# A change to a kernel

A Trainium2 kernel in raw Bass. Each change is traced through the code before it is run; then its result is given, and at the end why.

## The inputs

From the reference program:

~~~python
D_MODEL = 1024
BATCH = 1
SEQ = 256
DEPTH = 2
DEC_BATCH = 8
DEC_SEQ = 4
PAST_LEN = 256
PAGE_SIZE = 128
HEAD_DIM = 64
H_A = 8
H_B = 8
KV_B = 2
G_B = H_B // KV_B
H_IDX = 8
D_IDX = 64
MOBA_BLOCK = 256
MOBA_TOPK = 3
DSA_TOPK = 256
NUM_BUCKETS = 32
MAX_DISTANCE = 128
D_CONV = D_MODEL
CONV_W = 3
N_GROUPS = 4
EXPERTS_PER_GROUP = 8
N_EXPERTS = N_GROUPS * EXPERTS_PER_GROUP
EXPERT_TOPK = 2
D_EXPERT = D_MODEL // 2
EXPERT_ROWS = 128
MOBA_Q_CHUNK = 32
DSA_Q_CHUNK = 128
LN_EPS = 1e-5
N_ATTN_LAYERS = (DEPTH + 1) // 2
N_CONV_LAYERS = DEPTH // 2
ATTN_COLS = (H_A * HEAD_DIM, H_A * HEAD_DIM, H_A * HEAD_DIM,
             H_B * HEAD_DIM, KV_B * HEAD_DIM, KV_B * HEAD_DIM,
             H_IDX * D_IDX, D_IDX, H_IDX)
ATTN_SPLITS = tuple(int(s) for s in np.cumsum(ATTN_COLS)[:-1])
ATTN_IN = sum(ATTN_COLS)
ATTN_OUT = (H_A + H_B) * HEAD_DIM
kernel_name = 'hybrid_moba_dsa_shortconv_hmoe_step'
F32 = jnp.float32
~~~

The reference program's inputs, by name, type and shape:

~~~text
x_prompt: float32 [1, 256, 1024]
x_sample: float32 [8, 4, 1024]
cache_k_a: float32 [1, 20, 128, 8, 64]
cache_v_a: float32 [1, 20, 128, 8, 64]
cache_k_b: float32 [1, 20, 128, 2, 64]
cache_v_b: float32 [1, 20, 128, 2, 64]
cache_k_idx: float32 [1, 20, 128, 64]
state_conv: float32 [1, 8, 2, 1024]
page_table: int32 [8, 2]
rel_bias: float32 [32, 16]
w_attn_in: float32 [1, 1024, 2888]
w_attn_out: float32 [1, 1024, 1024]
w_conv_in: float32 [1, 1024, 3072]
conv_w: float32 [1, 3, 1024]
w_conv_out: float32 [1, 1024, 1024]
w_router_group: float32 [2, 1024, 4]
b_router_group: float32 [2, 4]
w_router_expert: float32 [2, 1024, 32]
b_router_expert: float32 [2, 32]
w_exp_gate: float32 [2, 32, 1024, 512]
w_exp_up: float32 [2, 32, 1024, 512]
w_exp_down: float32 [2, 32, 512, 1024]
ln_g: float32 [2, 2, 1024]
ln_b: float32 [2, 2, 1024]
~~~

## The kernel

This version passes the check below. Parts that the changes do not touch are left out, as marked.

~~~python
import math
from contextlib import ExitStack
import numpy as np
import concourse.bass as bass
from concourse import mybir
F32 = mybir.dt.float32
I32 = mybir.dt.int32
U32 = mybir.dt.uint32
ALU = mybir.AluOpType
ACT = mybir.ActivationFunctionType
AX = mybir.AxisListType
D = 1024
DC = D // 128
SEQ = 256
DEC_B, DEC_T = 8, 4
NS = DEC_B * DEC_T
NTOK = SEQ + NS
TILES = [(0, 128), (128, 128), (256, NS)]
STEPS = (0, 2, 1)
# ... lines 20 to 22 left out
PAST, PAGE = 256, 128
N_PAGES = PAST // PAGE
NK_S = PAST + DEC_T
HD, HA, HB, KVB, HI = 64, 8, 8, 2, 8
HEADS = HA + HB
# ... lines 28 to 35 left out
NE, NG, EPG, FE = 32, 4, 8, 512
# ... lines 37 to 42 left out
W_BLOCKS = [(2304, 512), (2816, 72), (0, 512), (512, 512), (1024, 512), (1536, 512), (2048, 256)]
QA, KA, QB, KB, QI, KI, KBS = 0, 4, 8, 12, 13, 17, 18
PROJ = ([(0, 128 * c, 128, QI + c, None, None) for c in range(4)]
# ... lines 46 to 51 left out
P_KI, P_IDX, P_VA, P_KB, P_END = 5, 8, 18, 24, 27
P_MOBA = 19
PROJ_END = [sum(1 for p in PROJ if p[0] <= k) for k in range(len(W_BLOCKS))]
C_ID, C_TRI, C_ONE, C_IOTA, C_STAY = 0, 128, 256, 384, 512
# ... lines 56 to 86 left out
def build_in(nc, t, ctx):
    def sem(name):
        return ctx.enter_context(nc.semaphore(name))
    TOTAL = 53200
    mem = ctx.enter_context(nc.sbuf_tensor("mem", [128, TOTAL], F32))
    def region(lo, hi):
        at = [lo]
        def take(*dims):
            n = int(np.prod(dims))
            a = mem[:, at[0]:at[0] + n]
            at[0] += n + n % 2
            assert at[0] <= hi, (lo, hi, at[0])
            names = "abcd"[:len(dims)]
            if len(dims) > 1:
                sizes = {x: d for x, d in zip(names[:-1], dims)}
                a = a.rearrange("p (" + " ".join(names) + ") -> p " + " ".join(names), **sizes)
            return a
        return take
    SLOT = 3 * DC * FE
    S0 = TOTAL - 3 * SLOT
    WORK = 9552
    common = region(0, WORK)
    CST = common(C_STAY)
# ... lines 110 to 120 stand in the diff
    HOTS = common(9 * NE)
    HOT, HOTK = HOTS[:, 0:3 * NE].rearrange("p (i e) -> p i e", i=3), HOTS[:, 3 * NE:9 * NE].rearrange("p (i e) -> p i e", i=6)
    LG, PEN, RANKT = common(NG + NE), common(NG), common(2, NE)
    STATS, MV, VE, RSTD = common(12), common(3, 2), common(3), common(3)
    LSUM, LMEAN, LSQ = common(3), common(3), common(3)
    XT_BANKS, LG_BANKS, RK_BANKS = (5, 6), (0, 4, 2), (7, 1, 3)
    ID, TRI, ONE = CST[:, C_ID:C_ID + 128], CST[:, C_TRI:C_TRI + 128], CST[:, C_ONE:C_ONE + 128]
    IOTA, IOTA_PAIR = CST[:, C_IOTA:C_IOTA + NE], CST[:, C_IOTA:C_IOTA + 2 * CAP]
# ... lines 129 to 132 left out
    slot0 = region(S0, S0 + SLOT)
    WOUT, V, KTOK = slot0(DC, D), slot0(3, 648), slot0(3, 704)
    att = region(S0 + SLOT, TOTAL)
    WIN = [att(DC, 512) for _ in range(3)]
    att_rest = region(S0 + 2 * SLOT, TOTAL)
# ... lines 138 to 152 stand in the diff
    SBIAS, SMASK, PS4, SCS = work(2, NK_S), work(NK_S), work(4, NK_S), work(NK_S + PADS_S)
    AC = work(C_END - C_STAY)
# ... lines 155 to 160 stand in the diff
    moe = region(WORK, S0)
    HID, HT, YP, OHP = moe(2, FE), moe(2, FC, CAP), moe(NYP, D), moe(2, 3, 2 * CAP)
    XROW = moe(2, D)
# ... lines 164 to 166 left out
    XT2 = XT.rearrange("p c n -> p (c n)")
# ... lines 168 to 176 left out
    SCW = X[NS:NS + 19, 2, :]
    LNR = [X[64 + 32 * p:65 + 32 * p, 2, :] for p in range(2)]
    bank = [ctx.enter_context(nc.psum_tensor(f"bank{i}", [128, 512], F32)) for i in range(8)]
    SHIFTS = 16
# ... lines 181 to 190 left out
    ld_const, ld_x, ld_small, ld_rb, ld_ln, ld_pt, ld_wout = (sem("ld_" + n) for n in ("const", "x", "small", "rb", "ln", "pt", "wout"))
    ld_win = [sem(f"ld_win{k}") for k in range(3)]
    st_rows, st_out, st_tab, ld_bias, ld_state = (sem(n) for n in ("st_rows", "st_out", "st_tab", "ld_bias", "ld_state"))
    dve_own = sem("dve_own")
    rb_set, tab_psum, tab_sb = (sem(n) for n in ("rb_set", "tab_psum", "tab_sb"))
    xT_psum, xT_evac, proj_psum, proj_evac = (sem(n) for n in ("xT_psum", "xT_evac", "proj_psum", "proj_evac"))
    ktok_psum, ktok_evac = sem("ktok_psum"), sem("ktok_evac")
    idx_psum, idx_relu, idx_acc, sel_ready, comb_ready = (sem(n) for n in ("idx_psum", "idx_relu", "idx_acc", "sel_ready", "comb_ready"))
    att_S, att_scored, att_exp, att_p, att_T, att_Tevac, att_O, att_Oevac = (
        sem("att_" + n) for n in ("S", "scored", "exp", "p", "T", "Tevac", "O", "Oevac"))
    ld_k = [sem(f"ld_k{k}") for k in range(3)]
    ld_v, ld_v_pool = sem("ld_v"), sem("ld_v_pool")
    kt_psum, kt_evac, k_new, q_zero, q_cut, smp_S, smp_Sevac, smp_relu = (
        sem(n) for n in ("kt_psum", "kt_evac", "k_new", "q_zero", "q_cut", "smp_S", "smp_Sevac", "smp_relu"))
# ... lines 205 to 207 left out
    op_psum, ln_part, ln_stat, ln_rstd, ln_done = (sem(n) for n in ("op_psum", "ln_part", "ln_stat", "ln_rstd", "ln_done"))
# ... lines 209 to 218 left out
    ix_used, oht_ready, cmb_psum = sem("ix_used"), sem("oht_ready"), sem("cmb_psum")
    x_alpha, y_used, pe_passed, pool_passed = sem("x_alpha"), sem("y_used"), sem("pe_passed"), sem("pool_passed")
# ... lines 221 to 226 left out
        def link(ins):
            n[0] += 1
            ins.then_inc(own, 1)
            eng.wait_ge(own, n[0])
        return link
    def wait(eng, s, value):
        if isinstance(value, int) and value <= 0:
            return
        eng.wait_ge(s, value)
# ... lines 236 to 241 left out
        before = sum(1 for e in range(layer * NE) if slot_of(0, e) == slot_of(layer, u))
# ... lines 243 to 247 left out
    SUM_BANKS = {0: (3, 5), 1: (7, 1)}
# ... lines 249 to 251 left out
    def sums(layer, pair, j):
        return 3 * (NPAIR * layer + pair) + j + 1
    LN_STEPS = (20, 21, 22, 23)
    NPAIR = NE // 2
# ... lines 256 to 259 left out
    AHEAD, NP, NSB = 4, 5, 2
# ... lines 261 to 269 left out
    k_caches = [(t["cache_k_a"].rearrange(pages), 0, 512), (t["cache_k_b"].rearrange(pages), 512, 128),
                (t["cache_k_idx"].rearrange("l p t d -> (l p) t d"), 640, 64)]
    v_caches = [(t["cache_v_a"].rearrange(pages), 0, 512), (t["cache_v_b"].rearrange(pages), 512, 128)]
    n_phys = k_caches[0][0].shape[0]
    def load_batch(eng, b, caches, buf, done):
        for pg in range(N_PAGES):
            page = eng.value_load(PGT[0:1, b * N_PAGES + pg:b * N_PAGES + pg + 1].bitcast(I32), min_val=0, max_val=n_phys - 1)
            for cache, lo, n in caches:
                eng.dma_start(buf[:, pg, lo:lo + n], cache[page]).then_inc(done, 16)
# ... lines 279 to 283 left out
    def _(sp):
        w_in = t["w_attn_in"][0].rearrange("(c p) n -> p c n", p=128)
        sp.dma_start(CST, t["consts"][:, 0:C_STAY]).then_inc(ld_const, 16)
        sp.dma_start(X[:, 0:2, :], t["x_prompt"][0].rearrange("(t p) d -> p t d", p=128)).then_inc(ld_x, 16)
        sp.dma_start(X[0:NS, 2, :], t["x_sample"].rearrange("b t d -> (b t) d")).then_inc(ld_x, 16)
        for k, (lo, n) in enumerate(W_BLOCKS):
            if k >= 3:
                sp.wait_ge(proj_psum, PROJ_END[k - 3])
# ... lines 292 to 295 left out
        def load_ln(k):
            sp.dma_start(LNP[:, 0, :], t["ln_g"][k // 2, k % 2].partition_broadcast(128)).then_inc(ld_ln, 16)
            sp.dma_start(LNP[:, 1, :], t["ln_b"][k // 2, k % 2].partition_broadcast(128)).then_inc(ld_ln, 16)
# ... lines 299 to 314 stand in the diff
        sp.dma_start(t["new_k_idx_prompt"].rearrange("l b t d -> (l b t) d").rearrange(tiled, p=128), KTOK[:, 0:2, 640:704]).then_inc(st_rows, 16)
# ... lines 316 to 325 stand in the diff
            load_batch(sp, b, v_caches, VRAW[b], ld_v)
        sp.wait_ge(att_Oevac, HEADS // 2)
        for b in range(4, 6):
            load_batch(sp, b, v_caches, VRAW[b], ld_v)
# ... lines 330 to 356 left out
        def experts(layer):
            base = NE * layer
# ... lines 359 to 364 stand in the diff
                    load_gate_up(layer, e + 1)
                load_down(layer, e)
            s = more[layer]
            full = sp.value_load(FLAG[0:1, layer:layer + 1].bitcast(I32), min_val=0, max_val=1)
            with sp.If(full > 0):
# ... lines 370 to 378 left out
                for j in range(6):
                    i = STEPS[j // 2]
                    lo, n = TILES[i]
                    sp.dma_start(YG[0:n, j, :], token_rows(yrows_d[layer], j % 2, lo, n)).then_inc(s["yl"], 16)
# ... lines 383 to 388 stand in the diff
        load_expert(0, 1)
        sp.wait_ge(op_psum, 3)
        experts(0)
        w_cv = t["w_conv_in"][0].rearrange("(c p) n -> p c n", p=128)
        def load_conv(half, parts=range(3)):
            for part in parts:
                lo = part * D + half * 512
# ... lines 396 to 424 left out
    def _(pool):
# ... lines 426 to 434 left out
        nc.gpsimd.tensor_scalar(TOKF[:, :, 0], TOKI[:, 0, :, 0].bitcast(I32), float(-2 * NTOK), None, ALU.add).then_inc(zero_set, 1)
# ... lines 436 to 440 left out
        for a in range(128 // SHIFTS):
            rows = slice(SHIFTS * a, SHIFTS * (a + 1))
            pool.dma_start(BM[rows], skew(DIST0 - 128 - SHIFTS * a, [[pitch - 1, SHIFTS], [TABLE_W, 17], [1, 256]])).then_inc(ld_bias, 16)
        for q in range(4):
            for g in range(2):
                pool.dma_start(SBIAS[32 * q:32 * q + 32, g, :],
                               skew(DIST0 - PAST + 8 * g * TABLE_W, [[TABLE_W, 8], [pitch - 1, 4], [1, NK_S]])).then_inc(ld_bias, 16)
        pool.dma_start(SMASK[0:NS, :], skew(DIST0 - PAST + 16 * TABLE_W, [[0, 8], [pitch - 1, 4], [1, NK_S]])).then_inc(ld_bias, 16)
        for layer in range(DEPTH):
# ... lines 450 to 455 left out
        def combine_mask(u):
            h, qt = HA + u // 2, u % 2
# ... lines 458 to 461 left out
            wait(pool, att_scored, 2 * HA + u - 3)
            nc.gpsimd.tensor_tensor(COMB[:, u % 4, 0:n], BM[:, h, 256 - n:256] if qt == 0 else BM[:, h, 0:n],
# ... lines 464 to 484 stand in the diff
            load_batch(pool, v, v_caches, VRAW[v], ld_v_pool)
        def rstd(k):
            for j, i in enumerate(STEPS):
                n = TILES[i][1]
                pool.wait_ge(ln_stat, 3 * k + j + 1)
                nc.gpsimd.tensor_tensor(RSTD[0:n, i:i + 1], VE[0:n, i:i + 1], NEGH[0:n], ALU.pow).then_inc(ln_rstd, 1)
        def experts(layer):
# ... lines 492 to 497 left out
            def gather(q):
                Q = NPAIR * layer + q
                pool.wait_ge(ix_ready, Q + 1)
                wait(pool, xg_T, 2 * (Q - 1))
# ... lines 502 to 510 left out
            with pool.If(full > 0):
                pool.wait_ge(xg_T, 2 * NPAIR * (layer + 1))
# ... lines 513 to 550 left out
    def _(act):
        def copy(out, in_):
            return nc.scalar.copy(out, in_)
# ... lines 554 to 565 left out
        def route(layer):
            for j, i in enumerate(STEPS):
                lo, rows = TILES[i]
# ... lines 569 to 573 left out
                nc.scalar.activation(L8[0:n, 0:NG], L8[0:n, 0:NG], ACT.Exp, bias=GT[0:n, 0:1],
                                     accum_out=GSUM[0:n, i:i + 1]).then_inc(ro_exp, 1)
# ... lines 576 to 585 left out
        def evac_proj(g):
            _, _, n, chunk, tile, col = PROJ[g]
            act.wait_ge(proj_psum, g + 1)
            src = bank[proj_bank(g)]
# ... lines 590 to 593 left out
            elif chunk is None:
                rows = TILES[tile][1]
# ... lines 596 to 610 left out
        def exps(u):
            n = 128 * (u % 2 + 1)
            act.wait_ge(att_scored, u + 1)
            nc.scalar.activation(PB[:, u % NP, 0:n], PB[:, u % NP, 0:n], ACT.Exp, bias=MX[:, u:u + 1], scale=-1.0,
                                 accum_out=SUM[:, u:u + 1]).then_inc(att_exp, 1)
        def evac_T(u):
            act.wait_ge(att_T, u + 1)
            wait(act, att_O, u - 1)
            copy(PTB[:, u % 2, 0:u % 2 + 1, :], bank[t_bank(u)][:, 0:128 * (u % 2 + 1)].rearrange("p (a b) -> p a b", b=128)).then_inc(att_Tevac, 1)
        def evac_O(c):
            act.wait_ge(att_O, 4 * c + 4)
            y = YA[:, c, :] if c < HA // 2 else YT[:, c, 0:SEQ]
            copy(y, bank[o_bank(4 * c)][:, 0:SEQ]).then_inc(att_Oevac, 1)
        def unit(u):
            evac_T(u)
            if u + AHEAD < 2 * HEADS:
                exps(u + AHEAD)
            if u % 4 == 0 and u > 0:
                evac_O(u // 4 - 1)
# ... lines 630 to 637 left out
        for u in range(AHEAD):
            exps(u)
        for k in range(P_END - P_MOBA):
            evac_proj(P_MOBA + k)
# ... lines 642 to 665 stand in the diff
        for js in ((0, 1), (2, 3)):
            for j in js:
                act.wait_ge(smp_scored, j + 1)
                nc.scalar.activation(PS4[:, j, :], PS4[:, j, :], ACT.Exp, bias=SMX[:, j:j + 1],
                                     accum_out=SSUM[:, j:j + 1]).then_inc(smp_exp, 1)
            for j in js:
                act.wait_ge(smp_T, j + 1)
                copy(PT[:, j, 0:2, :], bank[2 + j % 2][:, 0:256].rearrange("p (a b) -> p a b", b=128))
                copy(PT[0:NS, j, 2, :], bank[2 + j % 2][0:NS, 256:384]).then_inc(smp_Tevac, 1)
# ... lines 675 to 678 left out
        def experts(layer):
            base = NE * layer
            def gathered(q, half):
                Q = base // 2 + q
                act.wait_ge(xg_T, 2 * Q + half + 1)
                wait(act, gu_psum, 2 * Q - 2)
                copy(XGT[q % 2][:, 4 * half:4 * half + 4, :],
                     bank[1 if q == 0 and half == 1 else 0][:, 0:8 * CAP].rearrange("p (c n) -> p c n", c=4)).then_inc(xg_evac, 1)
            def output(e):
                E, k, q = base + e, e % 2, e // 2
                act.wait_ge(dn_psum, E + 1)
                wait(act, cmb_psum, sums(layer, q - 2, 2))
# ... lines 691 to 694 left out
            def norm_row(n):
                act.wait_ge(ln_rows, 4 * layer + n + 1)
                copy(LNP[:, n // 2, 512 * (n % 2):512 * (n % 2) + 512], bank[6][:, :]).then_inc(ln_set, 1)
            def step(e):
                E, k, q = base + e, e % 2, e // 2 + 1
                act.wait_ge(gu_psum, E + 1)
                wait(act, ht_T, E - 1)
# ... lines 702 to 713 left out
            for i, (_, n) in enumerate(TILES):
                nc.scalar.activation(X[0:n, i, :], X[0:n, i, :], ACT.Copy, scale=ALPHA).then_inc(x_alpha, 1)
            for e in range(NE):
                step(e)
# ... lines 718 to 725 stand in the diff
                        act.wait_ge(s["T"], n + 1)
                        copy(XGT[0][:, :, 0:CAP], bank[0][:, 0:DC * CAP].rearrange("p (c n) -> p c n", c=DC)).then_inc(s["Tevac"], 1)
                        act.wait_ge(s["gu"], n + 1)
                        silu(HID[CAP:2 * CAP, 0, :], bank[2][0:CAP, :]).then_inc(s["silu"], 1)
                        act.wait_ge(s["dn"], n + 1)
                        for half in range(2):
                            last = copy(YP[0:CAP, 0, 512 * half:512 * half + 512], bank[6][CAP * half:CAP * half + CAP, :])
                        last.then_inc(s["y"], 1)
                act.wait_ge(s["st"], 16 * n_more)
            with act.Else():
# ... lines 736 to 755 stand in the diff
        evac_xT(2)
        for j in range(DC):
            k = j % 2
            act.wait_ge(cv_psum, 3 * j + 1)
            wait(act, cv_u, j - 1)
            copy(HSB[:, k, :], bank[3 * k][:, 0:NTOK]).then_inc(cv_h, 1)
        act.wait_ge(cv_lT, 1)
        copy(ULT[0:18, 0:512], bank[6][0:18, :])
        copy(ULT[0:18, 512:D], bank[7][0:18, :]).then_inc(cv_lsb, 1)
# ... lines 765 to 768 left out
    def _(dve):
        link = linker(dve, dve_own)
        V_ = nc.vector
# ... lines 772 to 805 left out
        def score(u):
# ... lines 807 to 809 left out
            wait(dve, att_T, u - NP + 1)
            if h < HA:
                bias = BM[:, h, 128:256] if qt == 0 else BM[:, h, :]
            else:
                dve.wait_ge(comb_ready, u - 2 * HA + 1)
                bias = COMB[:, u % 4, 0:n]
            V_.tensor_tensor_reduce(PB[:, u % NP, 0:n], bank[S_BANKS[u % NSB]][:, 0:n], bias, -QK_SCALE, 3e38,
                                    ALU.add, ALU.min, MX[:, u:u + 1]).then_inc(att_scored, 1)
# ... lines 818 to 822 left out
        def weigh_heads():
            dve.wait_ge(w_psum, 1)
            for g in range(2):
                link(V_.tensor_tensor(WVT, bank[3][:, 8 * g:8 * g + 8], HM, ALU.mult))
                link(V_.tensor_reduce(WV[:, g:g + 1], WVT, AX.X, ALU.add))
                V_.tensor_scalar(WM[:, g, :], PAT[:, 32 * g:32 * g + 32], WV[:, g:g + 1], None, ALU.mult).then_inc(w_mat, 1)
# ... lines 829 to 835 stand in the diff
                return QKVT[lo:lo + 64, chunk, SEQ:NTOK].rearrange("p (b q) -> p b q", b=DEC_B)
            V_.tensor_copy(QAS[p:p + 64, c, :, 4 * h:4 * h + 4], cut(p, QA + c))
# ... lines 838 to 844 stand in the diff
            V_.tensor_tensor(PS4[:, 2 + g, :], bank[5][:, 0:NK_S], SBIAS[:, 1, :], ALU.add).then_inc(smp_Sevac, 1)
        for r in range(2 * ROUNDS_P):
            select_prompt(r)
        weigh_heads()
        for u in range(AHEAD):
            score(u)
        for u in range(2 * HEADS):
# ... lines 852 to 862 stand in the diff
        def norm_sample(j):
            g = j % 2
# ... lines 865 to 867 left out
            V_.tensor_tensor(PN[:, j, :].rearrange("p (b q) -> p b q", b=DEC_B),
                             PS4[:, j, PAST:NK_S].unsqueeze(1).to_broadcast([128, DEC_B, DEC_T]),
                             NEW[:, 32 * g:32 * g + 32].rearrange("p (b q) -> p b q", b=DEC_B), ALU.mult).then_inc(smp_p, 1)
# ... lines 871 to 876 left out
        V_.tensor_scalar(SMASK[0:NS, :], SCS[0:NS, 0:NK_S], TAKEN / 2, NEG, ALU.is_ge, ALU.mult).then_inc(sc_mask, 1)
        mask = HM.unsqueeze(2).to_broadcast([128, 8, HD])
        for g in range(2):
            dve.wait_ge(smp_O, g + 1)
            V_.tensor_tensor(OM[:, 0, g, :].rearrange("p (h d) -> p h d", h=HA),
                             bank[4 + g][:, :].rearrange("p (h d) -> p h d", h=HA), mask, ALU.mult).then_inc(smp_cut, 1)
# ... lines 883 to 910 left out
        def mixed(layer, j):
# ... lines 912 to 914 left out
            parts = ([bank[2 * i + half][:, :] for half in range(2)] if n == 128
# ... lines 916 to 970 left out
        def find_rows(layer, q):
            Q = NPAIR * layer + q
            dve.wait_ge(ix_psum, Q + 1)
            found, hit = bank[q if q < 2 else 0][:, 0:4], HITS[:, q:q + 1]
            link(V_.tensor_scalar(hit, found[:, 1:2], -0.5, 1.5, ALU.mult, ALU.add))
            V_.tensor_scalar(IDXG[:, q:q + 1].bitcast(I32), found[:, 0:1], hit, float(2 * NTOK), ALU.mult, ALU.add).then_inc(ix_ready, 1)
            for i, (lo, _) in enumerate(TILES):
                V_.tensor_scalar(TOKS[:, q, i:i + 1], found[:, 0:1], hit, float(2 * NTOK - lo), ALU.mult, ALU.add)
            link(V_.tensor_scalar(GA, found[:, 1:2], -1.0, 2.0, ALU.mult, ALU.add))
            V_.tensor_scalar(GB, found[:, 1:2], 0.5, -0.5, ALU.mult, ALU.add)
            link(V_.tensor_tensor(GA, found[:, 2:3], GA, ALU.mult))
            V_.scalar_tensor_tensor(SLOTG[:, q:q + 1], found[:, 3:4], GB, GA, ALU.mult, ALU.add).then_inc(ix_used, 1)
# ... lines 983 to 1025 left out
        def experts(layer):
# ... lines 1027 to 1047 left out
            with dve.If(full > 0):
# ... lines 1049 to 1056 left out
                for j in range(6):
                    i, k = STEPS[j // 2], j % 2
                    n = TILES[i][1]
                    V_.scalar_tensor_tensor(X[0:n, i, :], YG[0:n, j, :], TOKF[0:n, i, 2 + k:3 + k], X[0:n, i, :],
                                            ALU.mult, ALU.add).then_inc(s["zero"], 1)
# ... lines 1062 to 1064 left out
            for j, i in enumerate(STEPS):
                n = TILES[i][1]
                dve.wait_ge(cmb_psum, sums(layer, NPAIR - 1, j))
                parts = ([bank[b][:, :] for b in SUM_BANKS[i]] if n == 128
                         else [SMALL_SUM[NS * r:NS * r + NS, :] for r in range(4)])
# ... lines 1070 to 1077 stand in the diff
                x = X[0:n, i, :]
                if j == 0:
                    dve.wait_ge(ln_set, 4 * (layer + 1))
                dve.wait_ge(ln_stat, m)
                link(V_.scalar_tensor_tensor(x, x, LMEAN[0:n, i:i + 1], LNP[0:n, 0, :], ALU.add, ALU.mult))
                dve.wait_ge(ln_rstd, m)
                V_.scalar_tensor_tensor(x, x, RSTD[0:n, i:i + 1], LNP[0:n, 1, :], ALU.mult, ALU.add).then_inc(ln_done, 1)
# ... lines 1085 to 1089 left out
        for j in range(DC):
# ... lines 1091 to 1098 left out
            V_.tensor_tensor(us[:, :, 2:6], HSB[:, k, SEQ:NTOK].rearrange("p (b q) -> p b q", b=DEC_B),
                             gate_c[:, SEQ:NTOK].rearrange("p (b q) -> p b q", b=DEC_B), ALU.mult).then_inc(cv_u, 1)
# ... lines 1101 to 1113 left out
    def _(pe):
        mm = nc.tensor.matmul
        def tr(out, in_, n):
            return nc.tensor.transpose(out, in_, ID[0:n, 0:n] if n is not None else ID[CAP:2 * CAP, CAP:2 * CAP])
        def bias_table():
            pe.wait_ge(ld_rb, 32)
            mm(bank[7][0:17, 0:TABLE_W], RB[0:33, :], OH[0:33, :], start=True, stop=True).then_inc(tab_psum, 1)
        def transpose_x(k, steps=range(3)):
            for j in steps:
                i = STEPS[j]
                n = TILES[i][1]
                for half in range(2):
                    m = 6 * k + 2 * j + half
                    wait(pe, xT_evac, m - 1)
                    for c in range(4):
                        last = tr(bank[XT_BANKS[half]][:, 128 * c:128 * c + n], X[0:n, i, 128 * (4 * half + c):128 * (4 * half + c + 1)], n)
                    last.then_inc(xT_psum, 1)
        def idle_products(out, n):
            acc = ACC.rearrange("p a n -> p (a n)")
# ... lines 1133 to 1141 stand in the diff
        pe.wait_ge(ld_x, 32)
        transpose_x(0)
        pe.wait_ge(xT_evac, 6)
        def project_in(g):
            load, lo, n, chunk, tile, _ = PROJ[g]
            if g == 0 or PROJ[g - 1][0] != load:
                pe.wait_ge(ld_win[load % 3], 16 * (load // 3 + 1))
            wait(pe, proj_evac, g - 3 if g < P_MOBA else g - 1)
            w = WIN[load % 3][:, :, lo:lo + n]
            out = bank[proj_bank(g)]
            for c in range(DC):
# ... lines 1153 to 1156 left out
                elif chunk is None:
                    tok, rows = TILES[tile]
# ... lines 1159 to 1161 left out
            last.then_inc(proj_psum, 1)
        def keys_to_tokens(g):
            (lo, n), part = TILES[g // 2], g % 2
            wait(pe, ktok_evac, g - 2)
# ... lines 1166 to 1179 left out
        def scores(u):
            h, qt = u // 2, u % 2
            n, p = 128 * (qt + 1), 64 * (h % 2)
            if h < HA:
                q, k = QA + h // 2, KA + h // 2
            else:
                b = h - HA
                q, k = QB + b // 2, KB if b % 2 == b // (HB // KVB) else KBS
            wait(pe, att_scored, u - NSB + 1)
            mm(bank[S_BANKS[u % NSB]][:, 0:n], QKVT[p:p + 64, q, 128 * qt:128 * qt + 128], QKVT[p:p + 64, k, 0:n],
               start=True, stop=True).then_inc(att_S, 1)
        def transpose_p(u):
            pe.wait_ge(att_p, u + 1)
            wait(pe, att_Tevac, u - 1 if u < 2 * HA else u)
            for kt in range(u % 2 + 1):
                last = tr(bank[t_bank(u)][:, 128 * kt:128 * kt + 128], PB[:, u % NP, 128 * kt:128 * kt + 128], 128)
            last.then_inc(att_T, 1)
        def values(u):
            h, qt = u // 2, u % 2
            pe.wait_ge(att_Tevac, u + 1)
            if u % 4 == 0:
                wait(pe, att_Oevac, u // 4 - 1 if u <= 2 * HA else u // 4)
            col = 64 * h if h < HA else 512 + 64 * ((h - HA) // (HB // KVB))
            out = bank[o_bank(u)][64 * (h % 2):64 * (h % 2) + 64, 128 * qt:128 * qt + 128]
            for kt in range(qt + 1):
                last = mm(out, V[:, kt, col:col + 64], PTB[:, u % 2, kt, :], start=kt == 0, stop=kt == qt)
            last.then_inc(att_O, 1)
        def unit(u):
            if u + AHEAD == 2 * HA:
                pe.wait_ge(proj_evac, P_KB)
            if u + AHEAD < 2 * HEADS:
                scores(u + AHEAD)
            transpose_p(u)
            if u >= 1:
                if u - 1 == 2 * HA:
                    pe.wait_ge(proj_evac, P_END)
                values(u - 1)
        for g in range(P_MOBA):
# ... lines 1218 to 1222 left out
            if g == P_IDX:
                pe.wait_ge(proj_evac, P_KI)
# ... lines 1225 to 1231 left out
        pe.wait_ge(proj_evac, P_VA - 2)
        for u in range(AHEAD):
            scores(u)
        for k in range(P_END - P_MOBA):
            project_in(P_MOBA + k)
            if k == 0:
                pe.wait_ge(proj_evac, P_VA)
# ... lines 1239 to 1241 left out
        def transpose_keys(b, j):
            pe.wait_ge(ld_k[b % 3], 16 * 3 * N_PAGES * (b // 3 + 1))
            wait(pe, kt_evac, 3 * b + j)
            out = bank[KEY_BANK]
            if j < 2:
                for c in range(4):
                    last = tr(out[:, 128 * c:128 * c + 128], KRAW[b % 3][:, j, 128 * c:128 * c + 128], 128)
            else:
                for pg in range(N_PAGES):
# ... lines 1251 to 1288 stand in the diff
                for r in range(4):
                    last = mm(bank[4][NS * r:NS * r + NS, 0:D // 4], feat[:, c, lo:lo + NS],
                              w[:, c, D // 4 * r:D // 4 * (r + 1)], start=c == 0, stop=c == DC - 1)
            last.then_inc(op_psum, 1)
        def project(i, half, feat, w, chunks=range(DC)):
            lo, n = TILES[i]
            for c in chunks:
                rows = YA[:, c, lo:lo + n] if feat is YT and c < 4 and lo < SEQ else feat[:, c, lo:lo + n]
# ... lines 1297 to 1300 left out
        pe.wait_ge(kt_evac, 3 * DEC_B)
# ... lines 1302 to 1311 left out
        def values_sample(mixer, g, lo, n):
            for kt in range(3):
                for r in range(4):
                    rows = slice(32 * r, 32 * r + 32)
# ... lines 1316 to 1356 left out
        def ranks(layer, j):
            pe.wait_ge(ro_hot, 3 * layer + j + 1)
            out, (_, n) = bank[RK_BANKS[j]], TILES[STEPS[j]]
            for q in range(j):
                rows = TILES[STEPS[q]][1]
                mm(out[0:n, 0:NE], ONE[0:rows, 0:n], HOT[0:rows, STEPS[q], :], start=q == 0, stop=False)
            last = mm(out[0:n, 0:NE], TRI[0:n, 0:n], HOT[0:n, STEPS[j], :], start=j == 0, stop=True)
            if j == 2:
                for q in range(3):
                    rows = TILES[STEPS[q]][1]
# ... lines 1367 to 1387 left out
        def experts(layer):
# ... lines 1389 to 1410 left out
            def find_rows(q):
                Q = NPAIR * layer + q
                pe.wait_ge(oh_ready, Q + 1)
                for j, (_, n) in enumerate(TILES):
                    last = mm(bank[q if q < 2 else 0][:, 0:4], OHP[0:n, q % 2, j, :], TOKF[0:n, j, :], start=j == 0, stop=j == 2)
                last.then_inc(ix_psum, 1)
# ... lines 1417 to 1439 left out
            def add_tile(q, i):
# ... lines 1441 to 1449 left out
                last.then_inc(cmb_psum, 1)
            def add_pair(q, tiles):
                pe.wait_ge(oht_ready, NPAIR * layer + q + 1)
# ... lines 1453 to 1455 left out
            def norm_row(n):
# ... lines 1457 to 1459 left out
                mm(bank[6][:, :], ONE[64 + 32 * p:65 + 32 * p, :], LNR[p][:, 512 * half:512 * half + 512],
                   start=True, stop=True).then_inc(ln_rows, 1)
            def step(e):
                E, k, s, v = base + e, e % 2, slot_of(layer, e), e // 2 % 2
                pe.wait_ge(xg_evac, 2 * (base // 2 + e // 2 + 1))
                wait(pe, ht_evac, E if e > 1 else base)
# ... lines 1466 to 1473 stand in the diff
                    gathered(e // 2 + 1, 0)
                if e > 0:
# ... lines 1476 to 1481 stand in the diff
                    add_pair(e // 2 - 1, STEPS[0:2])
                if e >= 3 and e % 2 == 1:
# ... lines 1484 to 1523 left out
        experts(0)
        pe.wait_ge(ld_state, 32)
# ... lines 1526 to 1536 stand in the diff
            half = j // 4
            if j % 4 == 0:
                pe.wait_ge(ld_wc[half], 48)
            wait(pe, cv_z, j - 1)
# ... lines 1541 to 1578 left out
~~~

## The check

Each version is built for the chip and then run in the instruction-level simulator with its race detector on. The run must end, and the outputs must be finite and agree with the reference within bounds. A version can fail by a data race, a semaphore race, a deadlock, NaN or inf, wrong values, a read of memory that it has not written, or a refusal by the build. The simulator fills memory that was never written with NaN and refuses most reads of bytes that still belong to an earlier tile.

## Change 1, to the kernel above

~~~diff
--- before.py
+++ after.py
@@ -110,11 +110,12 @@
     X = common(3, D)
     XT = common(DC, NTOK)
     LNP = common(2, D)
+    KT_LNP = LNP.rearrange("p a d -> p (a d)")[:, 0:6 * NK_S].rearrange("p (c n) -> p c n", c=6)
     WR = common(DEPTH, DC, NG + NE)
     RBI = common(DEPTH, NG + NE)
     SLOTI, SLOTQ, TOKI, IDXC, FLAG = common(6), common(6), common(2, 3, 2), common(2), common(2)
     TOKF, IDXG, HITS, SLOTG, TOKS = common(3, 4), common(NE // 2), common(NE // 2), common(NE // 2), common(NE // 2, 3)
-    GA, GB = common(1), common(1)
+    GA, GB, PSUMS = common(1), common(1), common(4)
     ZERO = common(2 * SLOTS // 128)
     NEGH, L8, GT, GATE, EF, RK, QQ, SLOTF = common(1), common(8), common(6), common(6), common(6), common(6), common(6), common(6)
     TOP8, GIX, EIX, GSUM, RR, DEN = common(8), common(8), common(8), common(3), common(3), common(3)
@@ -138,15 +139,17 @@
     QKVT, BM = att_rest(19, NTOK), att_rest(17, 256)
     PB, COMB = att_rest(5, 256), att_rest(4, 256)
     YT = XT
-    sample = region(S0 + SLOT, S0 + SLOT + 3 * 4096)
-    KRAW = [sample(N_PAGES, 704) for _ in range(2)]
-    KTB = [sample(6, NK_S) for _ in range(2)]
+    in_win = [region(S0 + SLOT + 4096 * k, S0 + SLOT + 4096 * (k + 1)) for k in range(3)]
+    KRAW = [in_win[1](N_PAGES, 704) for _ in range(2)]
+    KTB = [in_win[0](6, NK_S) for _ in range(2)]
+    KTA = [k[:, 0:4, :] for k in KTB] + [XT[:, 0:4, 0:NK_S], KT_LNP[:, 0:4, :]]
     over_bm = region(S0 + 2 * SLOT + 19 * NTOK, TOTAL)
     KRAW.append(over_bm(N_PAGES, 704))
-    VRAW = [sample(N_PAGES, 640) for _ in range(2)] + [over_bm(N_PAGES, 640) for _ in range(4)] + [a[:, :, 0:640] for a in KRAW[0:2]]
-    OM = region(S0 + SLOT + 2 * N_PAGES * 704, S0 + 2 * SLOT)(2, 2, 512)
-    QAS, QBS, QIS, PT = sample(4, DEC_B, 32), sample(DEC_B, 32), sample(DEC_B, 32), sample(4, 3, 128)
-    RIS = [sample(NK_S) for _ in range(2)]
+    VRAW = [in_win[k](N_PAGES, 640) for k in (1, 2)] + [over_bm(N_PAGES, 640) for _ in range(4)] + [a[:, :, 0:640] for a in KRAW[0:2]]
+    OM = region(S0 + SLOT, S0 + SLOT + 2 * 6 * NK_S)(2, 2, 512)
+    QAS, QBS, PT = in_win[2](4, DEC_B, 32), in_win[2](DEC_B, 32), in_win[2](4, 3, 128)
+    QIS = in_win[0](DEC_B, 32)
+    RIS = [in_win[0](NK_S) for _ in range(2)]
     work = region(WORK, S0)
     PTB, SELM, ACC, RELU = work(2, 2, 128), work(2, 256), work(2, 256), work(4, 256)
     YA = RELU
@@ -155,6 +158,8 @@
     TAB, RB = work(TABLE_W), work(17)
     MX, SUM, RIN = work(32), work(32), work(32)
     SMX, SSUM, SRIN, MX8, WVT, WV, WM, PGT, PN = work(4), work(4), work(4), work(8), work(8), work(2), work(2, 32), work(16), work(4, 32)
+    KT2 = work(2, NK_S)
+    KTC = [k[:, 4:6, :] for k in KTB] + [KT2, KT_LNP[:, 4:6, :]]
     REP, PAT, HM, NEW, OH = (AC[:, a - C_STAY:b - C_STAY] for a, b in (
         (C_REP, C_PAT), (C_PAT, C_HM), (C_HM, C_NEW), (C_NEW, C_OH), (C_OH, C_END)))
     NYP = 2
@@ -299,16 +304,20 @@
         def load_ln_rows(k):
             for p, name in enumerate(("ln_g", "ln_b")):
                 sp.dma_start(LNR[p], t[name][k // 2, k % 2].rearrange("(o d) -> o d", o=1)).then_inc(ld_ln, 16)
-        load_ln(0)
+        sp.wait_ge(ld_pt, 16)
+        sp.wait_ge(proj_psum, PROJ_END[4])
+        for b in range(2):
+            load_batch(sp, b, k_caches, KRAW[b], ld_k[b])
+        load_batch(sp, 0, v_caches, VRAW[0], ld_v)
+        sp.wait_ge(proj_psum, PROJ_END[5])
+        load_batch(sp, 1, v_caches, VRAW[1], ld_v)
         sp.wait_ge(proj_evac, len(PROJ))
         sp.dma_start(t["new_v_a_prompt"].rearrange(flat).rearrange(tiled, p=128), V[:, 0:2, 0:512]).then_inc(st_rows, 16)
         sp.dma_start(t["new_v_b_prompt"].rearrange(flat).rearrange(tiled, p=128), V[:, 0:2, 512:640]).then_inc(st_rows, 16)
         sp.dma_start(t["new_v_a_sample"].rearrange(flat), V[0:NS, 2, 0:512]).then_inc(st_rows, 16)
         sp.dma_start(t["new_v_b_sample"].rearrange(flat), V[0:NS, 2, 512:640]).then_inc(st_rows, 16)
-        sp.wait_ge(ld_pt, 16)
-        for b in range(2):
-            load_batch(sp, b, k_caches, KRAW[b], ld_k[b])
-            load_batch(sp, b, v_caches, VRAW[b], ld_v)
+        sp.wait_ge(att_scored, 2 * HA)
+        load_batch(sp, 2, k_caches, KRAW[2], ld_k[2])
         sp.wait_ge(ktok_evac, 6)
         sp.dma_start(t["new_k_a_prompt"].rearrange(flat).rearrange(tiled, p=128), KTOK[:, 0:2, 0:512]).then_inc(st_rows, 16)
         sp.dma_start(t["new_k_b_prompt"].rearrange(flat).rearrange(tiled, p=128), KTOK[:, 0:2, 512:640]).then_inc(st_rows, 16)
@@ -316,10 +325,8 @@
         sp.dma_start(t["new_k_a_sample"].rearrange(flat), KTOK[0:NS, 2, 0:512]).then_inc(st_rows, 16)
         sp.dma_start(t["new_k_b_sample"].rearrange(flat), KTOK[0:NS, 2, 512:640]).then_inc(st_rows, 16)
         sp.dma_start(t["new_k_idx_sample"].rearrange("l b t d -> (l b t) d"), KTOK[0:NS, 2, 640:704]).then_inc(st_rows, 16)
-        for b in range(2, DEC_B):
-            wait(sp, kt_psum, 3 * (b - 2))
-            if b == 2:
-                sp.wait_ge(att_scored, 2 * HA)
+        for b in range(3, DEC_B):
+            sp.wait_ge(kt_psum, 3 * (b - 2))
             load_batch(sp, b, k_caches, KRAW[b % 3], ld_k[b % 3])
         for b in range(6, DEC_B):
             sp.wait_ge(kt_psum, 3 * (b + 1))
@@ -359,6 +366,9 @@
             load_expert(layer, 2)
             sp.wait_ge(ln_done, 6 * layer + 3)
             load_ln_rows(2 * layer + 1)
+            if layer == 0:
+                sp.dma_start(SCW[0:16, :], t["state_conv"].rearrange("l b w d -> (l b w) d")).then_inc(ld_state, 16)
+                sp.dma_start(SCW[16:19, :], t["conv_w"][0]).then_inc(ld_state, 16)
             load_gate_up(layer, 3)
             for e in range(3, NE):
                 if e + 1 < NE:
@@ -383,6 +393,8 @@
                 sp.wait_ge(s["yl"], 96)
             with sp.Else():
                 sp.nop()
+        sp.wait_ge(smp_S, 2)
+        load_ln(0)
         sp.wait_ge(smp_O, 4)
         load_expert(0, 0)
         sp.wait_ge(smp_y, 2)
@@ -464,21 +476,22 @@
                                     SELM[:, qt, 0:n], ALU.add).then_inc(comb_ready, 1)
         def new_keys(b):
             lo = SEQ + DEC_T * b
-            wait(pool, smp_S, b - 1)
-            nc.gpsimd.tensor_copy(KTB[b % 2][:, 0:4, PAST:NK_S], QKVT[:, KA:KA + 4, lo:lo + DEC_T])
-            nc.gpsimd.tensor_copy(KTB[b % 2][:, 4, PAST:NK_S], QKVT[:, KB, lo:lo + DEC_T])
-            nc.gpsimd.tensor_copy(KTB[b % 2][0:64, 5, PAST:NK_S], QKVT[0:64, KI, lo:lo + DEC_T]).then_inc(k_new, 1)
+            wait(pool, smp_S, b // 4)
+            nc.gpsimd.tensor_copy(KTA[b % 4][:, :, PAST:NK_S], QKVT[:, KA:KA + 4, lo:lo + DEC_T])
+            nc.gpsimd.tensor_copy(KTC[b % 4][:, 0, PAST:NK_S], QKVT[:, KB, lo:lo + DEC_T])
+            nc.gpsimd.tensor_copy(KTC[b % 4][0:64, 1, PAST:NK_S], QKVT[0:64, KI, lo:lo + DEC_T]).then_inc(k_new, 1)
         pool.wait_ge(proj_evac, P_KB)
         nc.gpsimd.memset(QAS, 0.0)
-        nc.gpsimd.memset(QBS, 0.0).then_inc(q_zero, 1)
+        nc.gpsimd.memset(QBS, 0.0)
         for u in range(4):
             combine_mask(u)
         pool.wait_ge(proj_evac, P_END)
+        nc.gpsimd.memset(QIS, 0.0).then_inc(q_zero, 1)
         for b in range(DEC_B):
-            new_keys(b)
             for u in (4 + 2 * b, 5 + 2 * b):
                 if u < 2 * HB:
                     combine_mask(u)
+            new_keys(b)
         pool.wait_ge(ld_pt, 16)
         pool.wait_ge(att_Oevac, HEADS // 2)
         for v in range(2, 4):
@@ -642,24 +655,24 @@
             unit(2 * k)
             unit(2 * k + 1)
         def evac_keys(b, j):
-            wait(act, smp_S, b - 1)
+            wait(act, smp_S, b // 4)
             act.wait_ge(kt_psum, 3 * b + j + 1)
             src = bank[KEY_BANK][:, :].rearrange("p (a b) -> p a b", b=128)
             if j < 2:
-                copy(KTB[b % 2][:, 0:4, 128 * j:128 * j + 128], src).then_inc(kt_evac, 1)
+                copy(KTA[b % 4][:, :, 128 * j:128 * j + 128], src).then_inc(kt_evac, 1)
             else:
-                copy(KTB[b % 2][:, 4, 0:PAST], src[:, 0:2, :])
-                copy(KTB[b % 2][0:64, 5, 0:PAST], src[0:64, 2:4, :]).then_inc(kt_evac, 1)
+                copy(KTC[b % 4][:, 0, 0:PAST], src[:, 0:2, :])
+                copy(KTC[b % 4][0:64, 1, 0:PAST], src[0:64, 2:4, :]).then_inc(kt_evac, 1)
         def relu_sample(g):
-            act.wait_ge(smp_S, 4 * g + 4)
+            act.wait_ge(smp_S, g + 1)
             nc.scalar.activation(RIS[g], bank[6][:, 0:NK_S], ACT.Relu).then_inc(smp_relu, 1)
         for b in range(DEC_B):
+            evac_keys(b, 0)
             unit(2 * HA + 2 * b)
-            evac_keys(b, 0)
-            unit(2 * HA + 2 * b + 1)
             evac_keys(b, 1)
             if b == 4:
                 relu_sample(0)
+            unit(2 * HA + 2 * b + 1)
             evac_keys(b, 2)
         evac_O(HEADS // 2 - 1)
         relu_sample(1)
@@ -718,8 +731,8 @@
             output(NE - 1)
             s = more[layer]
             full = act.value_load(FLAG[0:1, layer:layer + 1].bitcast(I32), min_val=0, max_val=1)
-            act.wait_ge(cmb_psum, sums(layer, NPAIR - 1, 2))
             with act.If(full > 0):
+                act.wait_ge(cmb_psum, sums(layer, NPAIR - 1, 2))
                 with act.Fori(1, PASSES) as r:
                     with act.Fori(0, NE) as e:
                         n = (r - 1) * NE + e
@@ -736,20 +749,16 @@
                 act.nop()
         def row_stats(layer):
             for j, i in enumerate(STEPS):
-                n, m = TILES[i][1], 3 * (3 * layer + j)
+                n, m = TILES[i][1], 2 * (3 * layer + j)
                 x, junk, col = X[0:n, i, :], JUNK[0:n, :], slice(i, i + 1)
                 act.wait_ge(y_used, 3 * layer + j + 1)
-                nc.scalar.activation(junk, x, ACT.Identity, accum_out=LSUM[0:n, col]).then_inc(ln_part, 1)
+                nc.scalar.activation(LMEAN[0:n, col], LSUM[0:n, col], ACT.Copy, scale=-1.0 / D).then_inc(ln_part, 1)
                 act.wait_ge(ln_part, m + 1)
-                nc.scalar.activation(LMEAN[0:n, col], LSUM[0:n, col], ACT.Copy, scale=-1.0 / D).then_inc(ln_part, 1)
+                nc.scalar.activation(junk, x, ACT.Square, bias=LMEAN[0:n, col], accum_out=LSQ[0:n, col]).then_inc(ln_part, 1)
                 act.wait_ge(ln_part, m + 2)
-                nc.scalar.activation(junk, x, ACT.Square, bias=LMEAN[0:n, col], accum_out=LSQ[0:n, col]).then_inc(ln_part, 1)
-                act.wait_ge(ln_part, m + 3)
                 nc.scalar.activation(VE[0:n, col], LSQ[0:n, col], ACT.Copy, scale=1.0 / D, bias=EPS).then_inc(ln_stat, 1)
         route(0)
         experts(0)
-        act.dma_start(SCW[0:16, :], t["state_conv"].rearrange("l b w d -> (l b w) d")).then_inc(ld_state, 16)
-        act.dma_start(SCW[16:19, :], t["conv_w"][0]).then_inc(ld_state, 16)
         row_stats(0)
         act.wait_ge(cv_in_T, 1)
         copy(SCT, bank[0][:, 0:DC * 19].rearrange("p (c n) -> p c n", c=DC)).then_inc(cv_in, 1)
@@ -829,7 +838,6 @@
         def cut_query(h):
             if h == 0:
                 dve.wait_ge(q_zero, 1)
-                dve.wait_ge(proj_evac, P_KB)
             p, c = 64 * (h % 2), h // 2
             kv = 64 * (h // (HB // KVB))
             def cut(lo, chunk):
@@ -838,7 +846,7 @@
             V_.tensor_copy(QBS[kv:kv + 64, :, 4 * h:4 * h + 4], cut(p, QB + c))
             V_.tensor_copy(QIS[0:64, :, 4 * h:4 * h + 4], cut(p, QI + c)).then_inc(q_cut, 1)
         def bias_sample(g):
-            dve.wait_ge(smp_S, 4 * g + 4)
+            dve.wait_ge(smp_S, g + 1)
             link(V_.tensor_tensor_reduce(PS4[:, g, :], bank[4][:, 0:NK_S], SBIAS[:, 0, :], QK_SCALE, -3e38,
                                          ALU.add, ALU.max, SMX[:, g:g + 1]))
             V_.tensor_scalar(SMX[:, g:g + 1], SMX[:, g:g + 1], -1.0, None, ALU.mult).then_inc(smp_scored, 1)
@@ -852,11 +860,11 @@
             norm(u)
             if u + AHEAD < 2 * HEADS:
                 score(u + AHEAD)
-            if HA <= u < 2 * HA:
-                cut_query(u - HA)
             if 2 * HA <= u < 2 * HA + 2:
                 for g in range(3):
                     evac_ktok(3 * (u - 2 * HA) + g)
+            if 2 * HA <= u < 2 * HA + HB:
+                cut_query(u - 2 * HA)
             if u == 2 * HA + 9:
                 bias_sample(0)
         bias_sample(1)
@@ -1070,8 +1078,9 @@
                 for r, y in enumerate(parts):
                     w = D // len(parts)
                     x = X[0:n, i, w * r:w * r + w]
-                    last = V_.tensor_tensor(x, x, y, ALU.add)
-                last.then_inc(y_used, 1)
+                    last = V_.tensor_tensor_reduce(x, x, y, 1.0, 0.0, ALU.add, ALU.add, PSUMS[0:n, r:r + 1])
+                link(last)
+                V_.tensor_reduce(LSUM[0:n, i:i + 1], PSUMS[0:n, 0:len(parts)], AX.X, ALU.add).then_inc(y_used, 1)
                 dve.wait_ge(y_used, 3 * layer + j + 1)
             for j, i in enumerate(STEPS):
                 n, m = TILES[i][1], 3 * (2 * layer + 1) + j + 1
@@ -1133,9 +1142,8 @@
             for _ in range(n):
                 mm(out[:, :], acc[:, 0:128], acc, start=True, stop=True)
         def idle_products_of(out, n):
-            x = XT.rearrange("p c n -> p (c n)")
             for _ in range(n):
-                mm(out[:, :], ID, x[:, 0:512], start=True, stop=True)
+                mm(out[:, :], ID, CST, start=True, stop=True)
         pe.wait_ge(rb_set, 1)
         idle_products(bank[0], 4)
         pe.wait_ge(ld_const, 16)
@@ -1251,38 +1259,50 @@
                     tr(out[:, 128 * pg:128 * pg + 128], KRAW[b % 3][:, pg, 512:640], 128)
                     last = tr(out[0:64, 256 + 128 * pg:384 + 128 * pg], KRAW[b % 3][:, pg, 640:704], 128)
             last.then_inc(kt_psum, 1)
-        def scores_sample(b):
-            pe.wait_ge(kt_evac, 3 * b + 3)
-            pe.wait_ge(k_new, b + 1)
-            if b == 0:
+        def scores_four(g):
+            pe.wait_ge(kt_evac, 12 * g + 12)
+            pe.wait_ge(k_new, 4 * g + 4)
+            if g == 0:
                 pe.wait_ge(q_cut, HA)
                 pe.wait_ge(ktok_evac, 6)
-            if b == 4:
+            else:
                 pe.wait_ge(smp_Sevac, 1)
                 pe.wait_ge(smp_relu, 1)
-            rows = slice(32 * (b % 4), 32 * (b % 4) + 32)
             for c in range(4):
-                mm(bank[4][rows, 0:NK_S], QAS[:, c, b, :], KTB[b % 2][:, c, :], start=c == 0, stop=c == 3)
-            mm(bank[5][rows, 0:NK_S], QBS[:, b, :], KTB[b % 2][:, 4, :], start=True, stop=True)
-            mm(bank[6][rows, 0:NK_S], QIS[0:64, b, :], KTB[b % 2][0:64, 5, :], start=True, stop=True).then_inc(smp_S, 1)
+                for r in range(4):
+                    mm(bank[4][32 * r:32 * r + 32, 0:NK_S], QAS[:, c, 4 * g + r, :], KTA[r][:, c, :], start=c == 0, stop=c == 3)
+            for r in range(4):
+                mm(bank[5][32 * r:32 * r + 32, 0:NK_S], QBS[:, 4 * g + r, :], KTC[r][:, 0, :], start=True, stop=True)
+            for r in range(4):
+                last = mm(bank[6][32 * r:32 * r + 32, 0:NK_S], QIS[0:64, 4 * g + r, :], KTC[r][0:64, 1, :], start=True, stop=True)
+            last.then_inc(smp_S, 1)
         pe.wait_ge(proj_evac, P_END)
         for b in range(DEC_B):
-            unit(2 * HA + 2 * b)
+            u = 2 * HA + 2 * b
+            if u + AHEAD < 2 * HEADS:
+                scores(u + AHEAD)
+            if b == 4:
+                scores_four(0)
+            transpose_keys(b, 0)
+            transpose_p(u)
+            if b == 0:
+                pe.wait_ge(proj_evac, P_END)
+            values(u - 1)
             if b == 0:
                 pe.wait_ge(att_Oevac, HA // 2)
                 for g in range(3):
                     keys_to_tokens(g)
-            transpose_keys(b, 0)
-            unit(2 * HA + 2 * b + 1)
+            transpose_keys(b, 1)
+            if u + 1 + AHEAD < 2 * HEADS:
+                scores(u + 1 + AHEAD)
+            transpose_p(u + 1)
             if b == 0:
                 for g in range(3, 6):
                     keys_to_tokens(g)
-            transpose_keys(b, 1)
-            if b > 0:
-                scores_sample(b - 1)
             transpose_keys(b, 2)
+            values(u)
         values(2 * HEADS - 1)
-        scores_sample(DEC_B - 1)
+        scores_four(1)
         def project_small(feat, w):
             lo = TILES[2][0]
             for c in range(DC):
@@ -1466,8 +1486,8 @@
                 pe.wait_ge(ld_wg[s], gate_up_loads(layer, e // 6, e % 6))
                 gate_up(XGT[v][:, :, CAP * k:CAP * k + CAP], WG[s], WU[s], gate_up_bank(e),
                         (ld_wu[s], gate_up_loads(layer, e // 6, e % 6)), gu_part if e + 3 in IN_PARTS else None).then_inc(gu_psum, 1)
-                if e % 2 == 0 and e // 2 + 2 < NPAIR:
-                    find_rows(e // 2 + 2)
+                if e == 0:
+                    find_rows(2)
                 if e == 1:
                     hidden_turned(0)
                 if e % 2 == 1 and e // 2 + 1 < NPAIR:
@@ -1476,6 +1496,8 @@
                     output(e - 1)
                 if e % 2 == 1 and e // 2 + 1 < NPAIR:
                     gathered(e // 2 + 1, 1)
+                if e > 0 and e % 2 == 0 and e // 2 + 2 < NPAIR:
+                    find_rows(e // 2 + 2)
                 if e > 0:
                     hidden_turned(e)
                 if e >= 2 and e % 2 == 0:
@@ -1526,11 +1548,12 @@
         for c in range(DC):
             last = nc.tensor.transpose(bank[0][:, 19 * c:19 * c + 19], SCW[:, 128 * c:128 * c + 128], ID[NS:NS + 19, NS:NS + 19])
         last.then_inc(cv_in_T, 1)
-        pe.wait_ge(ln_stat, 4)
-        idle_products_of(bank[2], 4)
+        idle_products_of(bank[2], 5)
         for j in range(3):
             pe.wait_ge(ln_done, 3 + j + 1)
             transpose_x(2, [j])
+            if j < 2:
+                idle_products_of(bank[2], 2)
         pe.wait_ge(xT_evac, 18)
         pe.wait_ge(cv_in, 1)
         for j in range(DC):
~~~

### Trace

**1. The hunks, in order.**
- Layout: adds `KT_LNP` (a view of `LNP`) and `PSUMS`. Splits `sample` into three `in_win` regions. Adds `KTA`/`KTC` (four key buffers), moves `OM`, `QIS`, `RIS`, and adds `KT2` in `work`.
- SP: cache loads move earlier, `load_ln(0)` moves after `smp_S` 2, and the `SCW` loads move from ACT into `experts(0)`.
- Pool: `new_keys` goes to four buffers and follows the masks; `QIS` is zeroed.
- ACT: key evacuation is reordered, the `cmb_psum` wait moves inside `If`, and `row_stats` loses one pass.
- DVE: `cut_query` runs at u=16..23, `bias_sample` waits g+1, and sums go through `tensor_tensor_reduce`.
- PE: idle products read `CST`; `scores_four` replaces `scores_sample`; the loop is interleaved; `find_rows` moves; the `ln_stat` wait goes.

**2. Do the regions fit?** NK_S=260.
- `in_win[0]`: 2·1560+256+2·260 = 3896 of 4096.
- `in_win[1]`: 2·1408+1280 = 4096, exact.
- `in_win[2]`: 1280+1024+256+1536 = 4096, exact. `take` asserts `at[0] <= hi`, so exact is accepted.
- `OM` needs 2048 of 3120.
- `KT_LNP` needs 1560 of 2048.
- `work` grows by 520 floats and `common` by 4. TABLE_W, PADS_S and SLOTS are left out, so neither total can be formed.

**3. Do early loads hit live weights?** Block k uses WIN[k%3]: window 1 is last read by block 4, window 2 by block 5, window 0 by block 6. SP waits `proj_psum, PROJ_END[4]` before `KRAW[0..1]` and `VRAW[0]` (window 1), then `PROJ_END[5]` before `VRAW[1]` (window 2). `QAS`/`QBS` are zeroed after `proj_evac` 24, past block 5 (g=19..22). `QIS` and the `KTB` writes are in window 0; Pool waits `P_END`, and ACT reaches them after its own `evac_proj` of all 27. Each window is closed by its own wait. Who loads the page table is left out; SP waits `ld_pt`.

**4. `XT` and `LNP` as key buffers.** `KTA[2]` is XT chunks 0..3, columns 0..259. The projections that read XT end by `P_END`. `evac_O` writes YT only for c>=4 and YA otherwise, so chunks 0..3 are free. The old idle products read XT; they now read `CST`, width C_STAY, which is 512. `LNP` is now loaded only behind `sp.wait_ge(smp_S, 2)`, after the last score. `ld_ln` counts keep their order.

**5. Are the four buffers reused safely?** b=0..3 need no wait (`b // 4` is 0). For b=4..7 both writers wait `smp_S` 1. `last.then_inc(smp_S, 1)` is on the last matmul of `scores_four(0)`, and matmuls complete in order. PE waits `kt_evac` 12 and `k_new` 4, then 24 and 8. `relu_sample` and `bias_sample` now wait 1 and 2, matching two increments. The second four waits `smp_Sevac` 1 and `smp_relu` 1 before rewriting banks 4, 5, 6.

**6. Do interleaved starts in bank 4 clear each other?** Order is c outside, r inside. The Trainium skill's PSUM page says a first matmul clears bits over the bank × quadrants written, and r picks distinct 32-partition quadrants. Four open groups are independent.

**7. Deadlock in the loop, b=0.** PE: scores(20), keys(0,0), transpose_p(16), values(15), wait `att_Oevac` 4. ACT: evac_keys(0,0), evac_T(16), exps(20), evac_O(3), which needs values(15), already issued. exps(20) needs score(20), done by DVE before `evac_ktok`. Its mask 4 waits `att_scored` 17, met earlier. Tokens 3..5 follow transpose_p(17), which needs norm(17), and DVE does that before `evac_ktok(3)`. It moves.

**8. b=4.** PE: scores(28) wants `att_scored` 27, then the four wants `kt_evac` 12, `q_cut` 8 and `k_new` 4. ACT evac_keys(3,2) follows unit(23), whose exps(27) needs mask 11, built in Pool's b=3. DVE `cut_query(7)` ends iteration 23, after score(27), whose `att_S` 28 comes in PE's b=3. Pool's new_keys(4) waits `smp_S` 1 after masks 12 and 13; masks 14 and 15 serve units 30 and 31 only. ACT's evac_keys(4,0) waits the same value and owes PE nothing more. No cycle. Last, b=7: evac_keys(7,2) follows unit(31), whose `att_O` 30 is values(29), issued in b=7's first half. It closes.

**9. KEY_BANK at b=0.** keys(0,0) now precedes values(15) and the `att_Oevac` 4 wait. If KEY_BANK were `t_bank(15)` or `o_bank(12)`, ACT or PE would still be using it. The bank tables are left out. The retained `pe.wait_ge(proj_evac, P_END)` before the loop covers a projection bank. This remains an open risk rather than a finding.

**10. Queries and zeroing.** `q_zero` sits on Pool's last memset, after `P_END`, so the removed `P_KB` wait in `cut_query` is implied. The cuts fill `QIS[0:64]` for all 8 heads.

**11. SP reload order.** `KRAW[2]` waits `att_scored` 16 and covers BM heads 0..5, read only by finished units. b=3 waits `kt_psum` 3 and reloads `KRAW[0]`; b=7 waits 15 for `KRAW[1]`, last read by b=4. `ld_k` needs 96 per batch: 3 caches × 2 pages × 16.

**12. Row sums.** The reduce form elsewhere takes scale, seed, op0, op1 and accumulator, so 1.0, 0.0, add, add gives x+y and its sum. Only one operand is in PSUM. `link(last)` waits before `PSUMS` is read, as the Vector page's stale-read warning requires, and earlier parts precede `last` in the strict FIFO. `LSUM` is written before `y_used`, which ACT awaits. `ln_part` makes two increments per tile, m=2·(3·layer+j), with waits m+1 and m+2: j=0 gives 1, 2 and layer 1 j=2 gives 11, 12.

**13. The `cmb_psum` wait inside `If`.** On the Else path ACT may write `JUNK` after tile 0's `y_used` while PE combines tiles 2 and 1. If `JUNK` lay over `YP` or the one-hot tiles, that would race. Its definition is left out.

**14. `SCW` and idle products.** `SCW` is partitions 32..50 of X tile 2; printed expert code uses 0..31 and the LN rows 64 and 96. Two DMAs give `ld_state` 32, and PE waits the full sum. The idle products on bank 2 lose `ln_stat` 4, which had only guaranteed tile 0. Tile sums are in 3, 5, 7, 1; SMALL_SUM's bank is left out, but ln_stat 4 never covered tile 2 either. Later writes to bank 2 are PE's own.

**15. `find_rows` after output(e-1).** For even e>=2 it still lies between the `xg_evac` wait and the next step's gather in bank 0. A cycle would need DVE to await `ix_psum` before work that output(e-1) needs; DVE's order is left out.

**16. Weighing.** No printed line shows a fault. The riskiest new access is the key copy into `XT` and `LNP`, closed by `P_END` before it and `smp_S` 2 before `load_ln(0)`. Residual risks are KEY_BANK and `JUNK` (race), the `find_rows` order (deadlock) and the `work` total (build). A pass is expected.

Verdict before the run: it passes the check (chance of passing: 71 in 100).

### Result

The version passed the check. It also gave the right result on a Trainium2 chip.

## Why change 1 passed

A near version failed with a data race:

~~~text
RaceCondition: Single-core race (core 0)
WRITE(mem) without proper synchronization with prior op READ(mem) which is PE instruction #2019, but this WRITE is only synchronized with PE instructions through #2013.
Prior Instruction I-8420 :  PE Matmult out=[dt.float32@bank2_set:[[512, 128], [1, 512]]] in=[dt.float32@mem_set+3584:[[53200, 128], [1, 512]], dt.float32@mem_set:[[53200, 128], [1, 128]]] start_tensor_calc=True stop_tensor_calc=True tile_size=(128, 128) tile_position=(0, 0) 
Current Instruction I-2588 : ACT TensorCopy wait:S[xT_psum]>=13 out=[dt.float32@mem_set+3584:[[53200, 128], [288, 4], [1, 128]]] in=[dt.float32@bank5_set:[[512, 128], [1, 512]]]  update:S[xT_evac]++1
~~~

From that version to this one:

~~~diff
--- before.py
+++ after.py
@@ -1143,7 +1143,6 @@
                 mm(out[:, :], acc[:, 0:128], acc, start=True, stop=True)
         def idle_products_of(out, n):
-            x = XT.rearrange("p c n -> p (c n)")
             for _ in range(n):
-                mm(out[:, :], ID, x[:, 0:512], start=True, stop=True)
+                mm(out[:, :], ID, CST, start=True, stop=True)
         pe.wait_ge(rb_set, 1)
         idle_products(bank[0], 4)
~~~

The weak place is the new `idle_products_of(bank[2], 2)` between `transpose_x(2, [j])` calls. After the first transposes, ACT copies bank 5 into `XT` once `xT_psum` reaches 13, while PE may still be running the idle products. They are harmless because they now read `ID` and `CST`. The printed code writes `CST` only in the initial DMA, and PE waits for `ld_const`.

The near version read `x[:, 0:512]` of `XT`. Its message names that read at `mem_set+3584`, which is X's 3072 plus 512 for `CST`, so the start of `XT`. It also names ACT's write there, with `wait:S[xT_psum]>=13`. That increment sits on the last transpose of half 0. The wait covers PE through #2013 and the read is #2019. Four half-1 transposes and two idle products after #2013 fit that count, so the product is likely the second one after j=0.

In the kernel before the change, this block's four idle products stood before `transpose_x(2, [j])`. The `xT_psum` increments came later on PE, and the Trainium skill's TensorE page says matmuls complete in program order.

The deciding rule comes from the message and code: a semaphore wait orders only work up to its increment. The passing version's chip run was right; no chip run of the near version is shown.

The trace in hindsight. The forecast was right, but its reasons miss the real risk. Step 4 noticed "The old idle products read XT; they now read `CST`", yet used it only for the key buffers. Step 14 examined the idle products only for bank 2 and the lost `ln_stat` wait, not for their input against ACT's `XT` evacuation. Step 16 ranked the key copy as the riskiest access.

Steps 2, 9, 13, 14 and 15 rested on left-out lines (sizes, KEY_BANK, `JUNK`, SMALL_SUM's bank, DVE order). The pass settles those doubts for the build and the simulator; the chip run adds only that the result was right there.

To carry over. When filler matmuls are placed between a transpose and its evacuation, check their input as well as their output bank: another engine's wait covers PE only up to the increment, so a later read of the evacuation's destination races.
